# A change to a kernel

A Trainium2 kernel in Tile. Each change is traced through the code before it is run; then its result is given, and at the end why.

## The inputs

From the reference program:

~~~python
D_MODEL = 1024
BATCH = 1
SEQ = 512
DEPTH = 2
CTX_LEN = 256
GRID_W = 64
D_FF = 2816
N_MOD = 9
EPS = 1e-6
ROPE_BASE = 10000.0
Q_BLOCK = 128
MLA_HEADS = 8
MLA_NOPE = 64
MLA_ROPE = 32
MLA_V = 64
MLA_Q_LORA = 384
MLA_KV_LORA = 256
CONV_CH = 512
CONV_WIDTH = 31
HEAD_DIM = 64
GQA_HEADS = 8
GQA_KV_HEADS = 2
NA_HEADS = 8
WIN_H = 8
WIN_W = 16
EVEN_KV_COLS = MLA_KV_LORA + MLA_ROPE
EVEN_CONV_OFF = EVEN_KV_COLS + MLA_Q_LORA
EVEN_COLS = EVEN_CONV_OFF + 2 * CONV_CH
GQA_KV_W = GQA_KV_HEADS * HEAD_DIM
GQA_Q_W = GQA_HEADS * HEAD_DIM
NA_W = NA_HEADS * HEAD_DIM
ODD_KV_COLS = 2 * GQA_KV_W + 2 * NA_W
ODD_COLS = ODD_KV_COLS + GQA_Q_W + NA_W
MIX_OUT = MLA_HEADS * MLA_V + CONV_CH
kernel_name = "hybrid_conv_mla_gqa_natten_dit_block"
_drawn_inputs = setup_inputs
def setup_inputs(seed: int = 0) -> dict:
    key = jax.random.key(seed)
    k_x, k_c, k_ctx, k_cc, k_layers = jax.random.split(key, 5)
    inputs = {
        "x": jax.random.normal(k_x, (BATCH, SEQ, D_MODEL), jnp.float32),
        "c": jax.random.normal(k_c, (BATCH, D_MODEL), jnp.float32),
        "ctx": jax.random.normal(k_ctx, (BATCH, CTX_LEN, D_MODEL), jnp.float32),
        "c_ctx": jax.random.normal(k_cc, (D_MODEL,), jnp.float32),
    }
    layer_keys = jax.random.split(k_layers, DEPTH)
    for i in range(DEPTH):
        inputs.update(_layer_params(layer_keys[i], i))
    return inputs
def setup_inputs(seed=0):
    import zlib
    import numpy as np
    out = dict(_drawn_inputs(seed))
    spreads = {}
    factors = {'ctx': 3.265,
     'l0_mod_b': 3.49,
     'l0_ffn1_norm': 8.0,
     'l0_mix_norm': 8.0,
     'l0_mla_q_norm': 8.0,
     'l0_mla_w_uq': 3.418,
     'l0_mla_kv_norm': 8.0,
     'l0_mla_q_gain': 8.0,
     'l0_mla_k_gain': 8.0,
     'l0_conv_glu_b': 29.136,
     'l0_conv_dw_b': 30.141,
     'l0_conv_ln_g': 41.557,
     'l0_conv_ln_b': 38.529,
     'l0_ffn2_norm': 8.0,
     'l1_mod_b': 4.047,
     'l1_ffn1_norm': 8.0,
     'l1_mix_norm': 8.0,
     'l1_gqa_q_gain': 26.163,
     'l1_gqa_k_gain': 8.0,
     'l1_na_q_gain': 8.0,
     'l1_na_k_gain': 8.0,
     'l1_na_rpb': 57.869,
     'l1_ffn2_norm': 31.92}
    for name, (base, spread) in spreads.items():
        noise = np.random.default_rng([zlib.crc32(name.encode()), seed]).standard_normal(out[name].shape)
        drawn = base * np.exp(spread * noise) if base else spread * noise
        out[name] = __import__('jax').numpy.asarray(drawn.astype(out[name].dtype))
    for name, factor in factors.items():
        out[name] = (out[name] * factor).astype(out[name].dtype)
    return out
~~~

## The kernel

This version passes the check below. Parts that the changes do not touch are left out, as marked.

~~~python
from contextlib import ExitStack
import numpy as np
import concourse.bass as bass
import concourse.tile as tile
from concourse import mybir
F32 = mybir.dt.float32
F32R = mybir.dt.float32r
I32 = mybir.dt.int32
AF = mybir.ActivationFunctionType
ALU = mybir.AluOpType
AX = mybir.AxisListType
D = 1024
DFF = 2816
NF = DFF // 128
NL = 512
NC = 256
NT = NL + NC
EPS = 1e-6
CHUNKS = (8, 7, 7)
AREA = 1544
AREA_A = 1536
AREA_D = 1626
AREA_E = 1566
YW = NL + NC + 45
CW = NL + NC + 15
C1 = NL + 15
MLA_SCALE = 96.0 ** -0.5
HD_SCALE = 64.0 ** -0.5
NEG = -1.0e30
LNREG = ((0, 512, 0), (512, 768, C1))
PEC = (1, 3)
LN0 = 4
HI_ACT = True
LO_LATER = True
CONVHI = "pool"
KORD = (0, 1, 2, 5, 3, 4, 7, 6)
OSP = (38, 41, 44)
QNP = (0, 0, 0)
Q3 = 0
QN_E = lambda nc: nc.vector
PRE = ()
PRE1 = ()
NKE = lambda nc: nc.vector
OORD = (0, 1, 4, 2, 5, 3, 6, 7)
OSP1 = ((6, 4), (6, 7), (7, 2))
GS = 0
GT = 5
QTV = True
ROPE_E = lambda nc, i: nc.vector
LR, LT, LV = 2, 4, 7
ORD = "SLTXRHMUVB"
HD = 0
NLATE = 3
D0 = 4
RBD = 5
RBW = 1
EVQ = ((1, 3), (1, 2, 3, 4, 5), (1, 3))
NS0 = (0, 0, 1, 1)
EVB = (1, 1)
NQA = ()
RAWD = (0, 5)
BA = 1
SPLIT = (1, 1, 2, 4)
QUART = (3, 4, 6, 7)
QUART6 = (2, 4, 5, 6)
_COLS = {}
def _cols():
    if _COLS:
        return _COLS
    off = 0
    for name, n in (
        ("modb0", 72), ("modb1", 72), ("nrm0", 24), ("nrm1", 24), ("sel", 8),
        ("kvg", 2), ("qg", 3), ("gq96", 1), ("gk96", 1), ("glub", 8), ("dw", 124), ("dwb", 4),
        ("lng", 4), ("lnb", 4), ("gkr", 32), ("gqr", 32),
        ("gqq", 64), ("gqk", 64),
        ("ident", 128),
    ):
        _COLS[name] = (off, n)
        off += n
    _COLS["_n"] = (off, 0)
    return _COLS
class Kern:
    def __init__(self, tc, es, ins, out, dbg=None):
        self.tc = tc
        self.PTs, self.po = [], None
        self.pre = []
        self.cb = None
        self.HA = "D"
        self.nc = tc.nc
        self.I = ins
        self.out = out
        self.dbg = dbg or {}
        self.uid = 0
        self.pdn = 0
        pool = lambda n, b, **k: es.enter_context(tc.tile_pool(name=n, bufs=b, **k))
        const = pool("const", 1)
        self.wr = pool("wr", 2)
        self.mr = pool("mr", 2)
        self.ws = pool("ws", 3)
        self.tmp = pool("tmp", 8)
        self.cbp = pool("cbp", 1)
        self.st = pool("st", 8)
        self.sts = pool("sts", 24)
        self.psa = pool("psa", 2, space=bass.MemoryType.PSUM)
        self.psb = pool("psb", 1, space=bass.MemoryType.PSUM)
        self.pss = pool("pss", 2, space=bass.MemoryType.PSUM)
        nc = self.nc
        cols = _cols()
        self.sT = self.cbt()[:, 0:256].rearrange("p (k n) -> p k n", n=32)
        nc.sync.dma_start(self.sT, ins["cT"])
        nc.scalar.activation(self.sT, self.sT, AF.Silu)
        self.small = const.tile([128, cols["_n"][0]], F32, name="small")
        nc.scalar.dma_start(self.small, ins["small"])
        self.sl = pool("sl", 1)
        self.rb = const.tile([128, NT], F32, name="rb")
        self.acc = const.tile([128, NT], F32, name="acc")
        self.mod = [const.tile([128, 72, 2], F32, name=f"mod{i}") for i in range(2)]
        self.xs4 = const.tile([128, 32], F32, name="xs4")
        self.am = const.tile([128, 8, 2], F32, name="am")
        self.hg = const.tile([128, 8, 2], F32, name="hg")
        self.ones = const.tile([128, 128], F32, name="ones")
        nc.vector.memset(self.ones, 1.0)
        self.epst = const.tile([128, 1], F32, name="epst")
        nc.vector.memset(self.epst, EPS)
        self.identr = const.tile([128, 128], F32R, name="identr")
        nc.vector.tensor_copy(self.identr, self.col("ident"))
        self.gcomb = const.tile([128, 1], F32, name="gcomb")
        self.nagq = const.tile([128, 64], F32, name="nagq")
        self.evflip = 0
    def col(self, name):
        o, n = _cols()[name]
        return self.small[:, o:o + n]
    def nm(self, p):
        self.uid += 1
        return f"{p}{self.uid}"
    def area(self, tag):
        w = AREA_D if tag in ("D0", "D1") else AREA_E if tag[0] == "D" else AREA_A if tag[0] in "AE" else AREA
        return self.sl.tile([128, w], F32, name=self.nm(tag + "_"), tag=tag)
    def rows(self, tags, w, n=8, per=2):
        if isinstance(tags, str):
            tags = [tags + str(i) for i in range(4)]
        ts = [self.area(t) for t in tags[:(n + per - 1) // per]]
        return [ts[i // per][:, (i % per) * w:(i % per + 1) * w] for i in range(n)]
    def t768(self):
        return self.tmp.tile([128, CW + 1], F32, name=self.nm("t"), tag="t")[:, :NT]
    def cbt(self):
        return self.cbp.tile([128, 2048], F32, name=self.nm("cb"), tag="cb")
    def mt(self):
        return self.mr.tile([128, 1024], F32, name=self.nm("m"), tag="m")
    def stat(self, n):
        if n <= 8:
            return self.sts.tile([128, 8], F32, name=self.nm("sm"), tag="sm")[:, :n]
        return self.st.tile([128, 48], F32, name=self.nm("st"), tag="st")[:, :n]
    def pda(self):
        return self.psa.tile([128, 1024], F32, name=self.nm("pa"), tag="pa")
    def pdb(self):
        return self.psb.tile([128, 1024], F32, name=self.nm("pb"), tag="pb")
    def pd(self):
        self.pdn += 1
        return self.pdb() if self.pdn % 3 == 0 else self.pda()
    def p1(self):
        return self.pss.tile([128, 512], F32, name=self.nm("p1"), tag="p1")
    def mm(self, out, l, r, st, sp):
        self.nc.tensor.matmul(out, l.bitcast(F32R), r.bitcast(F32R), start=st, stop=sp)
    def mmf(self, out, l, r, st, sp):
        self.nc.tensor.matmul(out, l, r, start=st, stop=sp)
    def tt(self, o, a, b, op, e=None):
        (e or self.nc.vector).tensor_tensor(o, a, b, op=op)
    def stt(self, o, a, s, b, op0, op1):
        self.nc.vector.scalar_tensor_tensor(o, a, s, b, op0=op0, op1=op1)
    def raw(self, src, n):
        r = self.wr.tile([128, 1024], F32, name=self.nm("r"), tag="r")[:, :n]
        self.nc.sync.dma_start(r, src)
        return r
    def unit(self, src, n, pin=lambda i: i, r=None):
        r = self.raw(src, n) if r is None else r
        hi = self.ws.tile([128, 1024], F32R, name=self.nm("wh"), tag="wh")[:, :n]
        lo = self.ws.tile([128, 1024], F32R, name=self.nm("wl"), tag="wl")[:, :n]
        pin(self.nc.scalar.copy(hi, r))
        pin(self.nc.vector.tensor_tensor(lo, r, hi.bitcast(F32), op=ALU.subtract))
        return hi, lo
    def pcopy(self, o, a, s=1.0):
        self.nc.gpsimd.tensor_scalar(o, a, s, 1.0, op0=ALU.mult, op1=ALU.mult)
    def evac(self, o, a):
        self.evflip ^= 1
        if self.evflip:
            self.nc.scalar.copy(o, a)
        else:
            self.nc.vector.tensor_copy(o, a)
    def split(self, hi, lo, src, he="act"):
        hr = hi.bitcast(F32R)
        if he == "act":
            self.nc.scalar.copy(hr, src)
        elif he == "pool":
            self.pcopy(hr, src)
        else:
            self.nc.vector.tensor_copy(hr, src)
        self.tt(lo.bitcast(F32R), src, hi, ALU.subtract)
    def rstd(self, ss, n, inv_n, mul=None, pin=lambda i: i, bits=False):
        nc = self.nc
        v = self.stat(n)
        s = self.stat(n)
        r = self.stat(n)
        t = self.stat(n)
        if isinstance(inv_n, float):
            inv_n = [(lambda a: a, inv_n)]
        for sl, iv in inv_n:
            pin(nc.vector.tensor_scalar(sl(v), sl(ss), iv, EPS, op0=ALU.mult, op1=ALU.add))
        if bits:
            pin(nc.vector.tensor_scalar(s.bitcast(I32), v.bitcast(I32), 1, None, op0=ALU.logical_shift_right))
            pin(nc.vector.tensor_scalar(r.bitcast(I32), s.bitcast(I32), -1.0, float(0x5f3759df), op0=ALU.mult, op1=ALU.add))
        else:
            pin(nc.scalar.activation(s, v, AF.Sqrt))
            pin(nc.vector.reciprocal(r, s))
        for _ in range(3 if bits else 1):
            pin(nc.vector.scalar_tensor_tensor(t, r, -0.5, v, op0=ALU.mult, op1=ALU.mult))
            pin(nc.vector.tensor_tensor(t, t, r, op=ALU.mult))
            pin(nc.vector.scalar_tensor_tensor(r, t, 1.5, r, op0=ALU.add, op1=ALU.mult))
        if mul is not None:
            pin(nc.vector.tensor_scalar(r, r, mul, None, op0=ALU.mult))
        return r
    def rb_from_acc(self, inv_n, nt, t0=0):
        for f in self.rb_steps(inv_n, nt, lambda i: i, self.t768, t0):
            f()
# ... lines 225 to 229 left out
        def f0():
            c["ps"] = self.p1()
            for t in range(k):
                ts = slice(t0 + t * 128, t0 + (t + 1) * 128)
                pin(nc.tensor.matmul(c["ps"][:, t:t + 1], self.acc[:, ts], self.ones[:, 0:1], start=True, stop=True))
        def f1():
            r = self.rstd(c["ps"][:, :k], k, inv_n, None, pin, True)
            c["dg"] = buf()[:, :nt]
            pin(nc.vector.tensor_tensor(c["dg"].rearrange("p (t n) -> p t n", n=128), self.col("ident").unsqueeze(1).broadcast_to((128, k, 128)),
                                        r.unsqueeze(2).broadcast_to((128, k, 128)), op=ALU.mult))
        def f2(a, b):
            c[a] = self.p1()[:, 0:b - a]
            pin(nc.tensor.matmul(c[a], self.ones, c["dg"][:, a:b], start=True, stop=True))
        def f3(a, b):
            pin(nc.scalar.copy(self.rb[:, t0 + a:t0 + b], c[a]))
# ... lines 245 to 249 left out
    def mod_unit(self, both=False):
# ... lines 251 to 255 left out
        if both and k % 2:
            u = self.wr.tile([128, 1024], F32, name=self.nm("r"), tag="r")
        else:
            u = self.mr.tile([128, 1024], F32, name=self.nm("m"), tag="m")
        nc.sync.dma_start(u, self.I[f"modw{L}"][k * 128:(k + 1) * 128, m * 1024:(m + 1) * 1024])
        for c in range(4):
            nc.tensor.matmul(self.mps[32 * c:32 * c + 32, 0:256], self.sT[:, k, :], u[:, c * 256:(c + 1) * 256],
                             start=(k == 0), stop=(k == 7), tile_position=(0, 32 * c))
        self.mk += 1
        if self.mk < 8:
# ... lines 266 to 277 left out
    def mod_dve(self):
# ... lines 279 to 288 left out
        for v in range(nv):
            o = u
            if v < nv - 1:
                o = self.tmp.tile([128, CW + 1], F32, name=self.nm("t"), tag="t")[:, :512].bitcast(mybir.dt.bfloat16)
# ... lines 293 to 300 left out
    def mv(self, L, m):
        return 1 if L == 1 and m > 4 else 2
    def bg(self):
        if self.mq:
            self.mod_dve()
    def need(self, L, m):
        while (L, m) in self.mq:
            self.mod_dve()
    def set_am(self, L, j, m):
        g = self.col(f"nrm{L}")[:, j * 8:(j + 1) * 8].unsqueeze(2).broadcast_to((128, 8, 2))
        nv = self.mv(L, m)
        self.stt(self.am[:, :, :nv], self.mod[L][:, m * 8:(m + 1) * 8, :nv], 1.0, g[:, :, :nv], ALU.add, ALU.mult)
    def segs(self, lat_only):
        return ((0, NL, 0),) if lat_only else ((0, NL, 0), (NL, NT, 1))
    def sq_acc(self, d, b, a=0, pin=lambda i: i):
        x = self.xv[d][:, a:b]
        acc = self.acc[:, a:b]
        if d == 0:
            pin(self.nc.scalar.activation(acc, x, AF.Square))
        else:
            t = self.t768()[:, :b - a]
            pin(self.nc.scalar.activation(t, x, AF.Square))
            self.tt(acc, acc, t, ALU.add, self.nc.gpsimd)
# ... lines 324 to 333 left out
    def prep_rows(self, lat_only):
        W = 514 if lat_only else 770
        self.xh = self.rows("B", W)
        self.xl = self.rows("C", W)
    def prep_shift(self, L, m, lat_only):
        W = 514 if lat_only else 770
        sh = self.mod[L][:, m * 8:(m + 1) * 8, :]
        for d in range(8):
            sd = sh[:, d, 0:1].broadcast_to((128, 2)) if lat_only else sh[:, d, :]
            self.split(self.xh[d][:, W - 2:W], self.xl[d][:, W - 2:W], sd, "dve")
    def shift_cols(self, L, m):
        xs = self.xs4.rearrange("p (k s v) -> p k s v", k=8, s=2)
        self.split(xs[:, :, 0, :], xs[:, :, 1, :], self.mod[L][:, m * 8:(m + 1) * 8, :], "dve")
    def ffn(self, win, wout, lat_only, after, mid=None, late=None, fill=(), raws=(), split=None):
        nc = self.nc
        nt = NL if lat_only else NT
        W = nt + 2
# ... lines 351 to 360 left out
        off = 0
        d0 = 8 if split is None else D0
        if lat_only:
            v2 = lambda p: p.rearrange("p (b n) -> p b n", b=2)[:, :, :256]
# ... lines 365 to 395 left out
        def shifts():
            late[2]()
            for u, (wh, wl) in kept:
                for k in range(8):
                    ks = slice(k * 128, (k + 1) * 128)
                    self.mm(pt[u][:, 768:772], wh[:, ks], xs[:, k], k == 0, False)
                    self.mm(pt[u][:, 768:770], wl[:, ks], xs[:, k, 0:2], False, k == 7)
# ... lines 403 to 462 left out
    def set_hg(self, L, m, f):
        nv = self.mv(L, m)
        self.nc.vector.tensor_scalar(self.hg[:, :, :nv], self.mod[L][:, m * 8:(m + 1) * 8, :nv], f, None, op0=ALU.mult)
    def mix_rows(self):
        self.hh = self.rows("B", NT)
        self.hl = self.rows("C", NT)
# ... lines 469 to 478 left out
    def sweep(self, src, off, N, kper, tiles, first=None, mid=None):
        nd = (len(tiles) + 1) // 2
        pds = [self.pd() for _ in range(nd)]
        pt = [pds[i // 2][:, (i % 2) * 512:(i % 2) * 512 + N] for i in range(len(tiles))]
        kept = []
        def part(k, kn, w, ts_):
            wh, wl = w
            for kk in range(kn):
                ws = slice(kk * N, (kk + 1) * N)
                for t in ts_:
                    ts = slice(t * 128, (t + 1) * 128)
                    for j, (h, w) in enumerate(((self.hh, wh), (self.hl, wh), (self.hh, wl))):
                        self.mm(pt[t], h[k + kk][:, ts], w[:, ws], k + kk == 0 and j == 0, k + kk == 7 and j == 2)
        for k in range(0, 8, kper):
            kn = min(kper, 8 - k)
            kept.append((k, kn, self.unit(src[:, off + k * N:off + (k + kn) * N], kn * N)))
            part(*kept[-1], tiles[:first])
            if mid and k + kn == 4:
                mid()
        if first is not None:
            for a in kept:
                part(*a, tiles[first:])
        return pt
    def up_tile(self, ps, hi, lo, t, ws, c0, N):
        n = len(ws)
        ts = slice(t * 128, (t + 1) * 128)
        for k in range(n):
            wh, wl = ws[k]
            for j, (h, w) in enumerate(((hi, wh), (lo, wh), (hi, wl))):
                self.mm(ps[:, :N], h[k][:, ts], w[:, c0:c0 + N], k == 0 and j == 0, k == n - 1 and j == 2)
    def pin(self, ins):
        self.tc.keep_in_program_order(ins)
    def flow(self, items, wo, pre):
        nc = self.nc
        pin = self.pin
        st = {}
        later = []
        bias = {}
        put = []
        N = len(items)
        for i in range(N + LV):
            for o in ORD:
                if o == "B" and i + BA < N or o == "S" and i == 0:
                    for b in range(0 if o == "S" else i + BA, i + BA + (o == "B")):
                        if b not in bias:
                            bias[b] = items[b][4]() if len(items[b]) > 4 else None
                if o == "S" and i < N:
                    S, n = items[i][:2]
                    ps = S()
                elif o == "T" and LT <= i < N + LT:
                    P, _, m = st[i - LT]
                    pt = self.pdb()
                    for k in range(m // 128):
                        ks = slice(k * 128, (k + 1) * 128)
                        pin(nc.tensor.transpose(pt[:, ks], P[:, ks], self.col("ident")))
                    PT = self.t768()
                    pin(nc.scalar.copy(PT[:, :m], pt[:, :m]))
                    st[i - LT] = PT
                elif o == "R" and LR <= i < N + LR:
                    P, sm, m = st[i - LR]
                    ri = self.stat(1)
                    pin(nc.vector.reciprocal(ri, sm))
                    pin(nc.gpsimd.tensor_scalar(P[:, :m], P[:, :m], ri, 1.0, op0=ALU.mult, op1=ALU.mult))
                elif o == "M" and i < N:
                    if bias[i] is not None:
                        pin(nc.vector.tensor_tensor(ps[:, 0:256], ps[:, 0:256], bias.pop(i), op=ALU.add))
                    nm = self.stat(1)
                    pin(nc.vector.tensor_reduce(nm, ps[:, :n], axis=AX.X, op=ALU.max, negate=True))
                    P = self.t768()
                    sm = self.stat(1)
                    pin(nc.scalar.activation(P[:, :n], ps[:, :n], AF.Exp, bias=nm, accum_out=sm))
                    st[i] = (P, sm, n)
                elif o == "V" and i >= LV:
                    put.append(items[i - LV][2](st.pop(i - LV)))
                elif o == "H":
                    while len(put) > HD:
                        f = put.pop(0)
                        if f:
                            f()
                elif o == "L":
                    for f in later:
                        f()
                    later = []
                elif o == "U" and i in pre:
                    self.pre.append(self.unit(wo[len(self.pre)], 1024, pin))
                elif o == "X" and i < N:
                    later += [r for r in [f() for f in items[i][3]] if r]
        for f in later + put:
            if f:
                f()
    def pair_values(self, PT, second, col, v0, v1):
        self.PTs.append(PT)
        if not second:
            return
        if self.po is None:
            self.po = self.p1()
        n = len(v0)
        for kt in range(n):
            for i, v in enumerate((v0[kt], v1[kt])):
                self.pin(self.nc.tensor.matmul(self.po[i * 64:(i + 1) * 64, col:col + 128], v,
                                               self.PTs[i][:, kt * 128:(kt + 1) * 128], start=(kt == 0),
                                               stop=(kt == n - 1), tile_position=(0, i * 64)))
        self.PTs = []
    def put_heads(self, o, h, a, b, last):
        po = self.po[:, a:b]
        if last:
            self.po = None
        return lambda: self.put(o, h, po)
    def put(self, o, h, po):
        r = slice((h % 2) * 64, (h % 2) * 64 + 64)
        n = o.shape[-1] // 256
        ov = o.rearrange("p (a b n) -> p a b n", b=2, n=128)
        pv = po.rearrange("p (a n) -> p a n", a=n)
        self.pin(self.nc.vector.tensor_copy(ov[r, :, 0, :], pv[0:64]))
        self.pin(self.nc.vector.tensor_copy(ov[r, :, 1, :], pv[64:128]))
    def rope_tables(self, gname, cname, n, h):
        T = self.t768()[:, :4 * n * h].rearrange("p (i t j) -> p i t j", i=4, t=n)
        g = self.col(gname)
        tb = self.t768()[:, :2 * n * h]
        self.nc.sync.dma_start(tb, self.I[cname])
        cs, sn = (tb[:, i * n * h:(i + 1) * n * h].rearrange("p (t j) -> p t j", t=n) for i in range(2))
        g1 = g[:, :h].unsqueeze(1).broadcast_to((128, n, h))
        g2 = g[:, h:2 * h].unsqueeze(1).broadcast_to((128, n, h))
        for i, (a, b) in enumerate(((g1, cs), (g2, sn), (g1, sn), (g2, cs))):
            self.tt(T[:, i, :, :], b, a, ALU.mult)
        return T
    def conv_unit(self, c):
        nc = self.nc
        pp = []
        for gu in range(2):
            wh, wl = self.unit(self.I["wconv"][c * 2 + gu], 1024)
            p = self.pd()
            pp.append(p)
            for k in range(8):
                ks = slice(k * 128, (k + 1) * 128)
                for i, (w, x) in enumerate(((wh, self.hh), (wh, self.hl), (wl, self.hh))):
                    for a, b in ((0, 512), (512, 768)):
                        self.mm(p[:, a:b], w[:, ks], x[k][:, a:b], k == 0 and i == 0, k == 7 and i == 2)
        sg = self.t768()
        gb = self.col("glub")
        nc.scalar.activation(sg, pp[1][:, :768], AF.Sigmoid, bias=gb[:, 4 + c:5 + c])
        yl = self.yb[c][:, 15:527].rearrange("p (r w) -> p w r", r=8)
        self.stt(yl, pp[0][:, 0:512].rearrange("p (w r) -> p w r", r=8), gb[:, c:c + 1],
                 sg[:, 0:512].rearrange("p (w r) -> p w r", r=8), ALU.add, ALU.mult)
        self.stt(self.yb[c][:, 15 + C1:15 + C1 + NC], pp[0][:, 512:768], gb[:, c:c + 1], sg[:, 512:768], ALU.add, ALU.mult)
    def conv_fan(self, c, Y):
        nc = self.nc
        y = self.yb[c]
        n = CW + 28
        for s in range(4):
            for g in range(4):
                m = min(n, YW - s)
                e = (nc.sync, nc.scalar)[(s + g) % 2]
                e.dma_start(Y[g][32 * s:32 * s + 32, 0:m], y[32 * g:32 * g + 32, s:s + m])
    def conv_mm(self, c, Y):
        nc = self.nc
        wd = self.mt()
        nc.sync.dma_start(wd, self.I["wdw"][PEC.index(c)])
        p = self.pd()
        for j in range(8):
            for a, b, o in LNREG:
                for g in range(4):
                    nc.tensor.matmul(p[32 * g:32 * g + 32, a:b], wd[:, j * 128 + 32 * g:j * 128 + 32 * g + 32],
                                     Y[g][:, o + 4 * j:o + 4 * j + b - a], start=j == 0, stop=j == 7, tile_position=(0, 32 * g))
        for a, b, o in LNREG:
            nc.scalar.activation(self.cv[c][:, o:o + b - a], p[:, a:b], AF.Identity, bias=self.col("dwb")[:, c:c + 1])
    def conv_taps(self, c, lo, hi, pin=lambda i: i):
        nc = self.nc
        y = self.yb[c]
        cv = self.cv[c]
        dw = self.col("dw")[:, c * 31:(c + 1) * 31]
        for w in range(lo, hi):
            yw = y[:, w:w + CW]
            if w == 0:
                pin(nc.scalar.activation(cv, yw, AF.Identity, bias=self.col("dwb")[:, c:c + 1], scale=dw[:, 0:1]))
            else:
                pin(nc.vector.scalar_tensor_tensor(cv, yw, dw[:, w:w + 1], cv, op0=ALU.mult, op1=ALU.add))
    def conv_ln(self):
        nc = self.nc
        pin = self.pin
        cv = self.cv
        def centre(c):
            for a, b, o in LNREG:
                y = cv[c][:, o:o + b - a]
                pin(nc.vector.tensor_tensor(y, y, self.rb[:, a:b], op=ALU.add))
        def sq(c):
            t = self.acc if c == 0 else self.mt()
            for a, b, o in LNREG:
                pin(nc.scalar.activation(t[:, a:b], cv[c][:, o:o + b - a], AF.Square))
            if c:
                pin(nc.gpsimd.tensor_tensor(self.acc, self.acc, t[:, :NT], op=ALU.add))
        def scale(c):
            for a, b, o in LNREG:
                y = cv[c][:, o:o + b - a]
                pin(nc.vector.tensor_tensor(y, y, self.rb[:, a:b], op=ALU.mult))
        rb = self.rb_steps(1.0 / 512, NT, pin, self.mt)
        mm = lambda i: (rb[i](), rb[i + 1])[1]
        no = lambda: None
        st = [lambda c=c: (lambda: centre(c)) for c in range(4)]
        st += [f for c in range(4) for f in (lambda c=c: sq(c), no)]
        st += [no, lambda: mm(0), no, no, lambda: mm(2), no, lambda: mm(4), no]
        st += [lambda c=c: scale(c) for c in range(4)]
        return st
    def conv_act(self):
        nc = self.nc
        ops = []
        for c0, th, tl in ((0, "E0", "E1"), (2, "D2", "D3")):
            ss = []
            for c in (c0, c0 + 1):
                z = self.cv[c]
                s = self.t768()
                g = self.col("lng")[:, c:c + 1]
                bb = self.col("lnb")[:, c:c + 1]
                nc.scalar.activation(s[:, 0:512].rearrange("p (w r) -> p r w", r=8),
                                     z[:, 0:512].rearrange("p (r w) -> p r w", r=8), AF.Silu, bias=bb, scale=g)
                nc.scalar.activation(s[:, 512:768], z[:, C1:C1 + 256], AF.Silu, bias=bb, scale=g)
                ss.append(s)
            hi = self.rows([th], NT, 2)
            lo = self.rows([tl], NT, 2)
            for i in range(2):
                self.split(hi[i], lo[i], ss[i], CONVHI)
                ops.append((hi[i], lo[i]))
        return ops
    def even_mixer(self):
        nc = self.nc
        self.yb = self.rows(["D0", "D1"], YW, 4)
        self.cv = self.rows(["D2", "D3"], CW, 4)
        E0, E1, E2 = (self.area(n) for n in ("E0", "E1", "E2"))
        natB = [E0[:, 384 * t:384 * (t + 1)] for t in range(4)] + [E1[:, 384 * t:384 * (t + 1)] for t in range(2)]
        natA = [E1[:, 768 + 256 * t:1024 + 256 * t] for t in range(3)] + [E2[:, 256 * t:256 * (t + 1)] for t in range(3)]
        kr = E2[:, 768:960].rearrange("p (t n) -> p t n", t=6)
        Y = [self.area(n)[:, :CW + 28] for n in ("A0", "A1", "A2", "A3")]
        for a in Y:
            nc.gpsimd.memset(a[96:128, CW + 27:CW + 28], 0.0)
        for c in range(4):
            for a, b in ((0, 15), (527, 542), (YW - 15, YW)):
                nc.vector.memset(self.yb[c][:, a:b], 0.0)
        self.tt(self.gcomb[:, :], self.col("gq96"), self.col("gk96"), ALU.mult)
        pt = self.sweep(self.I["wA"], 0, 288, 3, range(6), 4)
        sA = self.stat(12)
        for t in range(6):
            nc.vector.tensor_copy(natA[t], pt[t][:, 0:256])
            nc.vector.tensor_copy(kr[:, t, :], pt[t][:, 256:288])
            junk = self.t768()
            nc.scalar.activation(junk[:, :256], pt[t][:, 0:256], AF.Square, accum_out=sA[:, 2 * t:2 * t + 1])
            nc.scalar.activation(junk[:, 256:288], pt[t][:, 256:288], AF.Square, accum_out=sA[:, 2 * t + 1:2 * t + 2])
        v2 = lambda a, i: a.rearrange("p (t i) -> p t i", i=2)[:, :, i]
        rA = self.rstd(sA, 12, [(lambda a: v2(a, 0), 1.0 / 256), (lambda a: v2(a, 1), 1.0 / 32)])
        for t in range(6):
            self.pcopy(natA[t], natA[t], rA[:, 2 * t:2 * t + 1])
        self.conv_unit(0)
        self.conv_unit(1)
        self.conv_fan(1, Y)
        self.conv_unit(2)
        self.conv_mm(1, Y)
        self.conv_unit(3)
        self.conv_fan(3, Y)
        pt = self.sweep(self.I["wB"], 0, 384, 2, range(6))
        sB = self.stat(6)
        for t in range(6):
            (nc.scalar.copy if EVB[0] else nc.vector.tensor_copy)(natB[t], pt[t])
            junk = self.t768()
            nc.scalar.activation(junk[:, :384], pt[t], AF.Square, accum_out=sB[:, t:t + 1])
        rB = self.rstd(sB, 6, 1.0 / 384)
        for t in range(6):
            nc.scalar.activation(natB[t], natB[t], AF.Copy, scale=rB[:, t:t + 1])
        self.conv_mm(3, Y)
        X = self.cbt()
        self.cb = None
        E3 = self.area("E3")
        wk = []
        for k, (hi, lo) in enumerate(((X[:, 0:1024], X[:, 1024:2048]), (E3[:, 0:1024], self.mt()))):
            r = self.raw(self.I["wukv"][k], 1024)
            self.split(hi, lo, r)
            wk.append((hi, lo))
        cq6 = self.rows("B", NT, 6)
        ck4 = self.rows(["B3", "C3"], NT, 4)
        ckh, ckl = ck4[:2], ck4[2:]
        cqh, cql = cq6[:3], cq6[3:]
        def lora_t(nat, hi, lo, n, gn):
            for k in range(n):
                p = self.pd()
                for t in range(6):
                    nc.tensor.transpose(p[:, t * 128:(t + 1) * 128], nat[t][:, k * 128:(k + 1) * 128], self.col("ident"))
                g = self.col(gn)[:, k:k + 1]
                nc.scalar.activation(hi[k].bitcast(F32R), p[:, :768], AF.Copy, scale=g)
                self.stt(lo[k].bitcast(F32R), p[:, :768], g, hi[k], ALU.mult, ALU.subtract)
        lora_t(natA, ckh, ckl, 2, "kvg")
        lora_t(natB, cqh, cql, 3, "qg")
        hv = lambda a: a.rearrange("p (h e) -> p h e", e=96)
        Ka = [self.area(n)[:, 0:1536] for n in ("A0", "A1", "A2")]
        K = [hv(a[:, i * 768:(i + 1) * 768]) for a in Ka for i in range(2)]
        h8 = lambda a: a.rearrange("p (h e) -> p h e", h=8)
        self.tt(kr, kr, v2(rA, 1).unsqueeze(2).broadcast_to((128, 6, 32)), ALU.mult)
        gk = self.col("gkr")
        self.tt(kr[:, 4:6, :], kr[:, 4:6, :], gk.unsqueeze(1).broadcast_to((128, 2, 32)), ALU.mult)
        T = self.rope_tables("gkr", "ropem", 4, 16)
        tm = [self.t768()[:, 0:64].rearrange("p (t j) -> p t j", t=4) for _ in range(4)]
        x1, x2 = kr[:, 0:4, 0:16], kr[:, 0:4, 16:32]
        for i, x in enumerate((x1, x2, x1, x2)):
            self.tt(tm[i], x, T[:, i, :, :], ALU.mult)
        self.tt(x1, tm[0], tm[1], ALU.subtract)
        self.tt(x2, tm[2], tm[3], ALU.add)
        for t in range(6):
            self.evac(K[t][:, :, 64:96], kr[:, t, :].unsqueeze(1).broadcast_to((128, 8, 32)))
        Qa = [self.area(n)[:, 0:1536] for n in ("E0", "E1", "C2")]
        Q = [hv(a[:, i * 768:(i + 1) * 768]) for a in Qa for i in range(2)]
        ws = [self.unit(self.I["wuq"][k], 768) for k in range(3)]
        T = self.rope_tables("gqr", "ropem", 4, 16)
        gq = self.col("gqr")
        for u in range(3):
            qp = Qa[u].rearrange("p (t h e) -> p t h e", t=2, e=96)
            qn, qr = qp[:, :, :, 0:64], qp[:, :, :, 64:96]
            sQ = self.stat(32)
            for i in range(2):
                t = u * 2 + i
                p = self.pda()
                self.up_tile(p, cqh, cql, t, ws, 0, 512)
                self.up_tile(p[:, 512:768], cqh, cql, t, ws, 512, 256)
                nc.scalar.copy(Q[t][:, :, 0:64], h8(p[:, 0:512]))
                nc.scalar.copy(Q[t][:, :, 64:96], h8(p[:, 512:768]))
                sq = self.t768()
                nc.scalar.activation(sq, p[:, 0:768], AF.Square)
                nc.vector.tensor_reduce(sQ[:, i * 8:i * 8 + 8], h8(sq[:, 0:512]), axis=AX.X, op=ALU.add)
                nc.vector.tensor_reduce(sQ[:, 16 + i * 8:24 + i * 8], h8(sq[:, 512:768]), axis=AX.X, op=ALU.add)
            rQ = self.rstd(sQ, 32, [(lambda a: a[:, 0:16], 1.0 / 64), (lambda a: a[:, 16:32], 1.0 / 32)], MLA_SCALE)
            rv = lambda a, n: a.rearrange("p (t h) -> p t h", t=2).unsqueeze(3).broadcast_to((128, 2, 8, n))
            self.tt(qr, qr, rv(rQ[:, 16:32], 32), ALU.mult)
            if u == 2:
                self.tt(qr, qr, gq.unsqueeze(1).unsqueeze(1).broadcast_to((128, 2, 8, 32)), ALU.mult)
                self.tt(qn, qn, rv(rQ[:, 0:16], 64), ALU.mult, nc.gpsimd if QNP[u] else None)
                continue
            tm = [self.t768()[:, 0:512].rearrange("p (t h s j) -> p t h s j", t=2, h=8, s=2) for _ in range(2)]
            for i in range(2):
                for s_ in range(2):
                    self.tt(tm[i][:, :, :, s_, :], qr[:, :, :, s_ * 16:s_ * 16 + 16],
                            T[:, 2 * i + s_, 2 * u:2 * u + 2, :].unsqueeze(2).broadcast_to((128, 2, 8, 16)), ALU.mult, ROPE_E(nc, i))
            self.tt(qr[:, :, :, 0:16], tm[0][:, :, :, 0, :], tm[0][:, :, :, 1, :], ALU.subtract)
            self.tt(qr[:, :, :, 16:32], tm[1][:, :, :, 0, :], tm[1][:, :, :, 1, :], ALU.add)
            self.tt(qn, qn, rv(rQ[:, 0:16], 64), ALU.mult, nc.gpsimd if QNP[u] else None)
        V = self.rows("C", 512, 6, 3)
        Kp = [a.rearrange("p (t h e) -> p t h e", t=2, e=96) for a in Ka]
        for t in range(6):
            i = t % 2
            p = self.pd()
            self.up_tile(p, ckh, ckl, t, wk, 0, 512)
            self.up_tile(p[:, 512:1024], ckh, ckl, t, wk, 512, 512)
            (nc.scalar.copy if EVB[1] else nc.vector.tensor_copy)(K[t][:, :, 0:64], h8(p[:, 0:512]))
            nc.scalar.copy(V[t], p[:, 512:1024])
            sq = self.t768()
            nc.scalar.activation(sq[:, 0:512], p[:, 0:512], AF.Square)
            if i == 0:
                sK = self.stat(16)
            nc.vector.tensor_reduce(sK[:, i * 8:i * 8 + 8], h8(sq[:, 0:512]), axis=AX.X, op=ALU.add)
            if i:
                rK = self.rstd(sK, 16, 1.0 / 64)
                kn = Kp[t // 2][:, :, :, 0:64]
                self.tt(kn, kn, rK.rearrange("p (t h) -> p t h", t=2).unsqueeze(3).broadcast_to((128, 2, 8, 64)), ALU.mult, QN_E(nc))
        for c in (0, 2):
            self.conv_taps(c, 0, 31)
        bufs = [self.rows(t, NT, 4) for t in (["B0", "B1"], ["B3", "C3"], ["E2", "E3"])]
        def quarter(h, j, pin=self.pin):
            kth, ktl, qth, qtl = (b[0:96, :] for b in bufs[h % 3])
            p = (self.p1() if pin == self.pin else self.pd())[0:96, 0:384]
            nat, hi, lo = (K, kth, ktl) if j < 2 else (Q, qth, qtl)
            t0 = (j % 2) * 3
            cs = slice(t0 * 128, t0 * 128 + 384)
            hi, lo = hi[:, cs], lo[:, cs]
            for t in range(3):
                pin(nc.tensor.transpose(p[:, t * 128:(t + 1) * 128], nat[t0 + t][:, h, :], self.col("ident")))
            g = self.gcomb[0:96, :] if j < 2 else self.ones[0:96, 0:1]
            if HI_ACT:
                pin(nc.scalar.activation(hi.bitcast(F32R), p, AF.Copy, scale=g))
            else:
                pin(nc.vector.tensor_scalar(hi.bitcast(F32R), p, g, None, op0=ALU.mult))
            f = lambda: pin(nc.vector.scalar_tensor_tensor(lo.bitcast(F32R), p, g, hi, op0=ALU.mult, op1=ALU.subtract))
            if pin == self.pin and LO_LATER:
                return f
            f()
        mu = self.pd()
        for a, b, o in LNREG:
            for c in range(4):
                nc.tensor.matmul(mu[:, a:b], self.ones, self.cv[c][:, o:o + b - a], start=c == 0, stop=c == 3)
        nc.scalar.activation(self.rb, mu[:, 0:NT], AF.Copy, scale=-1.0 / 512)
        for j in (2, 3, 0, 1):
            quarter(0, j, lambda i: i)
        ln = self.conv_ln()
        O = self.rows(["B2", "A3"], NT, 4)
        done = {}
        def osplit(j, pin=lambda i: i):
            if j < 2:
                if 0 not in orow:
                    orow[0] = self.rows(["E2", "E3"], NT, 4)
                hi, lo = orow[0][j], orow[0][2 + j]
            else:
                hi, lo = self.rows([("D0", "D1")[j - 2]], NT, 2)
            pin(nc.scalar.copy(hi.bitcast(F32R), O[j]))
            pin(nc.vector.tensor_tensor(lo.bitcast(F32R), O[j], hi, op=ALU.subtract))
            return hi, lo
        orow = {}
        def mk(h, t):
            gs, n = (((0, 512, 0), (512, 768, 512)), 768) if t < 4 else (((512, 768, 0),), 256)
            kt0, nk = (0, 6) if t < 4 else (4, 2)
            def S():
                kth, ktl, qth, qtl = (b[0:96, :] for b in bufs[h % 3])
                ts = slice(t * 128, (t + 1) * 128)
                s = self.pda()
                for j, (q, k) in enumerate(((qth, kth), (qtl, kth), (qth, ktl))):
                    for a, b, o in gs:
                        self.pin(nc.tensor.matmul(s[:, o:o + b - a], q[:, ts].bitcast(F32R), k[:, a:b].bitcast(F32R),
                                                  start=j == 0, stop=j == 2))
                return s
            def V_(PT):
                vs = [V[kt0 + kt][:, h * 64:(h + 1) * 64] for kt in range(nk)]
                self.pair_values(PT, t % 2, (t // 2) * 128, vs, vs)
                if t == 5:
                    return self.put_heads(O[h // 2], h, 0, 384, True)
            ex = []
            if Q3 and h == 0 and t == 0:
                ex.append(lambda: quarter(0, 3))
            if 1 <= t <= 4 and h < 7:
                ex.append(lambda: quarter(h + 1, t - 1))
            if h * 6 + t in OSP:
                ex.append(lambda: done.update({OSP.index(h * 6 + t): osplit(OSP.index(h * 6 + t), self.pin)}))
            if h * 6 + t >= LN0 and ln:
                ex.append(ln.pop(0))
            return S, n, V_, ex
        self.flow([mk(h, t) for h in range(8) for t in range(6)], self.I["wo0"], PRE)
        for f in ln:
            f = f()
            if f:
                f()
        ops = [osplit(j) if j not in done else done[j] for j in range(4)]
        return ops + self.conv_act()
    def rope_q(self, x, T, nh):
        tm = [self.t768()[:, 0:nh * 32].rearrange("p (h j) -> p h j", h=nh) for _ in range(4)]
        x1, x2 = x[:, :, 0:32], x[:, :, 32:64]
        e = (self.nc.vector, self.nc.gpsimd, self.nc.vector, self.nc.gpsimd)
        for i, y in enumerate((x1, x2, x1, x2)):
            self.tt(tm[i], y, T[i].unsqueeze(1).broadcast_to((128, nh, 32)), ALU.mult, e[i])
        self.tt(x1, tm[0], tm[1], ALU.subtract)
        self.tt(x2, tm[2], tm[3], ALU.add, self.nc.gpsimd)
    def head_stats(self, src, dst, sq, nh):
        self.nc.scalar.activation(sq[:, :nh * 64], src, AF.Square)
        self.nc.vector.tensor_reduce(dst, sq[:, :nh * 64].rearrange("p (h e) -> p h e", h=nh), axis=AX.X, op=ALU.add)
    def odd_mixer(self):
        nc = self.nc
        A0, A1, D2, D3, E2, E3 = (self.area(n) for n in ("A0", "A1", "D2", "D3", "E2", "E3"))
        h8 = lambda a: a.rearrange("p (h e) -> p h e", h=8)
        cq = [h8(A0[:, 512 * t:512 * (t + 1)]) for t in range(3)] + [h8(A1[:, 0:512])]
        ck = A1[:, 512:1280].rearrange("p (t h e) -> p t h e", t=6, h=2)
        nkr = [self.area(n)[:, 0:1536] for n in ("A2", "A3")]
        nk = [h8(a[:, 512 * t:512 * (t + 1)]) for a in nkr for t in range(3)]
        nqr = [D2[:, 0:1536], D3[:, 0:512]]
        nv = self.rows(["D0", "D1"], 512, 6, 3)
        nq = [h8(D2[:, 512 * t:512 * (t + 1)]) for t in range(3)] + [h8(D3[:, 0:512])]
        cv = D3[:, 512:1280].rearrange("p (t n) -> p t n", t=6)
        bias = self.rows(["E0", "E1"], 384, 8, 4)
        v64 = E2[:, 0:1536].rearrange("p (t n) -> p t n", t=3)
        X = self.cbt()
        self.cb = None
        tms = [X[:, i * 256:(i + 1) * 256] for i in range(3)]
        cnt = []
        mask = E3[:, 0:1024].rearrange("p (b y) -> p b y", b=4)
        nc.scalar.dma_start(mask, self.I["mask"].rearrange("p (b y) -> p b y", b=4))
        for h in range(8):
            nc.scalar.dma_start(bias[h], self.I["rpbT"][:, h * 384:(h + 1) * 384])
        W = self.I["wodd"]
        hv = lambda a, n: a.rearrange("p (h e) -> p h e", h=n)
        pt = self.sweep(W, 0, 512, 2, range(4))
        sq_ = self.stat(32)
        for t in range(4):
            (nc.scalar.copy if t in EVQ[0] else nc.vector.tensor_copy)(cq[t], hv(pt[t], 8))
            self.head_stats(pt[t], sq_[:, t * 8:(t + 1) * 8], self.t768(), 8)
        pt = self.sweep(W, 4096, 256, 4, range(6))
        sk_ = self.stat(12)
        for t in range(6):
            nc.vector.tensor_copy(ck[:, t], hv(pt[t][:, 0:128], 2))
            nc.scalar.copy(cv[:, t], pt[t][:, 128:256])
            self.head_stats(pt[t][:, 0:128], sk_[:, t * 2:(t + 1) * 2], self.t768(), 2)
        rq = self.rstd(sq_, 32, 1.0 / 64, HD_SCALE)
        rk = self.rstd(sk_, 12, 1.0 / 64)
        T = self.rope_tables("gqk", "ropeh", 4, 32)
        self.tt(ck, ck, rk.rearrange("p (t h) -> p t h", t=6).unsqueeze(3).broadcast_to((128, 6, 2, 64)), ALU.mult)
        for t in range(4):
            self.rope_q(ck[:, t], [T[:, i, t, :] for i in range(4)], 2)
        self.tt(ck[:, 4:6], ck[:, 4:6], self.col("gqk").unsqueeze(1).unsqueeze(1).broadcast_to((128, 2, 2, 64)), ALU.mult)
        T = self.rope_tables("gqq", "ropeh", 4, 32)
        for t in range(4):
            self.tt(cq[t], cq[t], rq[:, t * 8:(t + 1) * 8].unsqueeze(2).broadcast_to((128, 8, 64)), ALU.mult)
            self.rope_q(cq[t], [T[:, i, t, :] for i in range(4)], 8)
        tb = self.t768()[:, :128]
        nc.sync.dma_start(tb, self.I["nag"])
# ... lines 972 to 998 left out
        def gq_split(h, pin):
            if h == 0:
                gk[0] = self.mr.tile([128, 1024], F32R, name=self.nm("m"), tag="m")
                gk[0], gk[1] = gk[0][:, 0:512], gk[0][:, 512:1024]
            elif h > 1:
                gk[h] = self.ws.tile([128, 1024], F32R, name=self.nm("wh"), tag="wh")[:, 0:512]
# ... lines 1005 to 1009 left out
            def f():
                for ts, x in xs:
                    pin(nc.vector.tensor_tensor(pv[:, ts, 1, :], x, pv[:, ts, 0, :].bitcast(F32), op=ALU.subtract))
            return f
        def gq_T(h, pin):
            p = self.p1()
            for t in range(4):
                pin(nc.tensor.transpose(p[:, t * 128:(t + 1) * 128].bitcast(F32R), gk[h][:, t * 128:(t + 1) * 128], self.identr))
            return lambda: pin((nc.vector.tensor_copy if QTV else nc.scalar.copy)(QT[h % 2].bitcast(F32R), p))
        for h in range(2):
            gq_split(h, plain)()
        KH, KL, QT = [], [], []
# ... lines 1022 to 1041 left out
        P_ = self.pin
# ... lines 1043 to 1051 left out
        def na_split(h, j):
            if j == 0:
                pk[h] = [self.mr.tile([128, 1024], F32, name=self.nm("m"), tag="m") for _ in range(2)]
# ... lines 1055 to 1078 left out
        def mkg(h, t):
            g = h // 4
            def S():
                s = self.pda()
                q = QT[h % 2][:, t * 128:(t + 1) * 128]
                for j, k in enumerate((KH[g], KL[g])):
                    for a, b in ((0, 512), (512, 768)):
                        self.pin(nc.tensor.matmul(s[:, a:b], q.bitcast(F32R), k[:, a:b].bitcast(F32R), start=j == 0, stop=j == 1))
                return s
            def V_(PT):
                vs = [cv[:, kt, g * 64:(g + 1) * 64] for kt in range(6)]
                self.pair_values(PT, t % 2, (t // 2) * 128, vs, vs)
                if t == 3:
                    return self.put_heads(Og[h // 2], h, 0, 256, False)
            return S, 768, V_
        WS = (0, 64, 192, 256)
# ... lines 1095 to 1097 left out
            def values(ws):
                lat = [nv[ws // 128 + j] if ws % 128 == 0 else v64[:, ws // 128 + j, :] for j in range(2)]
                return [v[:, c] for v in lat + [nv[4], nv[5]]]
            def S():
                kb, q0, q1 = kqs[h % 2]
                s = self.pda()
                for a, o in ((WS[b], 0), (512, 256)):
                    for j in range(2):
                        self.pin(nc.tensor.matmul(s[:, o:o + 256], (q0, q1)[j][:, b * 128:(b + 1) * 128].bitcast(F32R),
                                                  kb[:, a:a + 256].bitcast(F32R), start=j == 0, stop=j == 1))
                return s
            def B():
                tm = tms[len(cnt) % 3]
                cnt.append(0)
                self.pin(nc.gpsimd.tensor_tensor(tm, bias[h][:, y0:y0 + 256], mask[:, b, :], op=ALU.add))
                return tm
            def V_(PT):
                self.pair_values(PT, b % 2, 256 + (b // 2) * 128, values(WS[b - b % 2]), values(WS[b - b % 2 + 1]))
                if b == 3:
                    return self.put_heads(On[h // 2], h, 256, 512, True)
# ... lines 1118 to 1135 left out
        def add(it, ex):
            items.append((it[0], it[1], it[2], ex) + tuple(it[3:]))
        L = lambda f, *a: (lambda: f(*a))
# ... lines 1139 to 1185 left out
    def dump(self, name):
        if name in self.dbg:
            for d in range(8):
                self.nc.gpsimd.dma_start(self.dbg[name][:, d, :self.xv[d].shape[-1]], self.xv[d])
    def build(self):
        nc = self.nc
        I = self.I
# ... lines 1193 to 1205 left out
        def shift0():
            self.shift_cols(0, 0)
            self.prep_shift(0, 0, False)
        for L in range(2):
            last = L == 1
            nt = NL if last else NT
            def gate(m):
                self.need(L, m)
                self.set_hg(L, m, 0.5)
            def spill(d, segs=self.segs(False)):
                for a, b, v in segs:
                    self.sq_acc(d, b, a)
                    if not (last and v):
                        nc.gpsimd.dma_start(I["xs"][:, d, a:b], self.xv[d][:, a:b])
            segs = self.segs(False)
            def halves(d, v):
                spill(d, segs[v:v + 1])
                if v and d == RBD:
                    self.rb_from_acc(1.0 / D, NL)
                    self.mix_rows()
# ... lines 1226 to 1229 left out
            def ready():
                self.need(L, 4)
                self.need(L, 3)
                self.set_am(L, 1, 4)
# ... lines 1234 to 1243 left out
            def after_mix(d):
                self.prep(d, last)
                self.sq_acc(d, nt)
            self.mix_out(I[f"wo{L}"], ops, L, last, after_mix)
            self.dump(f"mx_{L}")
            def mid2():
                if not last:
                    self.need(1, 1)
                    self.set_am(1, 0, 1)
                    self.need(1, 0)
                    self.prep_rows(False)
                    self.prep_shift(1, 0, False)
            def after2(d):
                if last:
                    nc.scalar.dma_start(self.out[:, d, :], self.xv[d])
                else:
                    self.prep(d, False)
                    self.sq_acc(d, NT)
# ... lines 1262 to 1264 left out
def _units(w):
    n = w.shape[1] // 128
    return np.ascontiguousarray(w.reshape(-1, 128, n, 128).transpose(2, 1, 0, 3).reshape(n, 128, -1))
def _win(w):
    w = w.reshape(8, 128, 2, NF, 128)
    return np.ascontiguousarray(w.transpose(3, 2, 1, 0, 4).reshape(NF * 2, 128, 1024))
def _wout(w):
    w = w.reshape(NF, 128, 8, 128)
    o, f0 = [], 0
    for n in CHUNKS:
        for d in range(8):
            o.append(w[f0:f0 + n, :, d].transpose(1, 0, 2).reshape(-1))
        f0 += n
    return np.concatenate(o)
def _rows(w):
    return np.ascontiguousarray(w.reshape(8, 128, -1).transpose(1, 0, 2).reshape(128, -1))
def _pp(v):
    return np.ascontiguousarray(v.reshape(-1, 128).T)
def _rope_perm(n):
    return np.concatenate([np.arange(0, n, 2), np.arange(1, n, 2)])
def _rope(dim):
    t = np.arange(NL)
    n = dim // 4
    inv = (np.float32(10000.0) ** (-np.arange(n, dtype=np.float32) / np.float32(n))).astype(np.float32)
    row = (t // 64).astype(np.float32)
    col = (t % 64).astype(np.float32)
    ang = np.concatenate([row[:, None] * inv, col[:, None] * inv], axis=-1).astype(np.float32)
    lay = lambda a: np.ascontiguousarray(_perm(a).reshape(4, 128, -1).transpose(1, 0, 2).reshape(128, -1).astype(np.float32))
    return lay(np.cos(ang)), lay(np.sin(ang))
def _perm(a):
    return a.reshape(8, 64, -1).transpose(1, 0, 2).reshape(NL, -1)
def _rpb_table(rpb):
    H = rpb.shape[0]
    T = np.zeros((128, H, 48, 8), rpb.dtype)
    pad = np.zeros((H, 15, 63), rpb.dtype)
    pad[:, :, 16:47] = rpb
    for c in range(16):
        for r in range(8):
            T[c * 8 + r] = pad[:, 7 - r:15 - r, 15 - c:63 - c].transpose(0, 2, 1)
    return T.reshape(128, -1)
def _mask():
    m = np.full((128, 4, 32, 8), NEG, np.float32)
    st = (0, 8, 24, 32)
    for b in range(4):
        for c in range(16):
            col = 16 * b + c
            s = min(max(col - 8, 0), 48) - st[b]
            m[c * 8:(c + 1) * 8, b, s:s + 16, :] = 0.0
    return m.reshape(128, -1)
# ... lines 1314 to 1327 left out
    def put(name, v):
        o, n = cols[name]
        small[:v.shape[0] if v.ndim == 2 else 128, o:o + n] = v
# ... lines 1331 to 1390 left out
def build(nc, arrays, dbg=()):
    ins = {}
    for n, v in arrays.items():
        ins[n] = nc.dram_tensor("in_" + n, v.shape, mybir.dt.from_np(v.dtype), kind="ExternalInput").ap()
    out = nc.dram_tensor("out_0", (128, 8, NL), F32, kind="ExternalOutput").ap()
    ins["xs"] = nc.dram_tensor("xs", (128, 8, NT), F32).ap()
    dg = {n: nc.dram_tensor("dbg_" + n, (128, 8, NT), F32, kind="ExternalOutput").ap() for n in dbg}
# ... lines 1398 to 1411 left out
~~~

## The check

Each version is built for the chip and then run in the instruction-level simulator with its race detector on. The run must end, and the outputs must be finite and agree with the reference within bounds. A version can fail by a data race, a semaphore race, a deadlock, NaN or inf, wrong values, a read of memory that it has not written, or a refusal by the build. The simulator fills memory that was never written with NaN and refuses most reads of bytes that still belong to an earlier tile. Tile gives a tile its slot at its first write; tiles of one tag take their slots in the order in which the code first writes them, while other ready work may be reordered; a deadlock over slots is found when the kernel is built. The race detector takes semaphore waits and drains, with what follows from them, as order. Queue order serves between TensorE's matmuls and transposes, except in the row-tile case below; on another engine it does not order a compute instruction's write after an earlier compute instruction's read, whatever the distance. It also counts as data races, when nothing orders them, two engines on one PSUM bank and 32-partition quadrant, reads included; two matmuls from different row tiles of one tiling mode into one bank and quadrant; and two Pool instructions in which different Q7 cores both read or both write the same 16 partitions, the cores being counted from each operand's start partition. A wait on an engine's compute instruction covers its earlier compute instructions. Most reads of SBUF or PSUM bytes last written under another tensor's name are refused, padding included.

## Change 1, to the kernel above

~~~diff
--- before.py
+++ after.py
@@ -51,8 +51,8 @@
 ORD = "SLTXRHMUVB"
 HD = 0
 NLATE = 3
-D0 = 4
-RBD = 5
+D0 = 3
+RBD = 3
 RBW = 1
 EVQ = ((1, 3), (1, 2, 3, 4, 5), (1, 3))
 NS0 = (0, 0, 1, 1)
@@ -630,16 +630,16 @@
                 m = min(n, YW - s)
                 e = (nc.sync, nc.scalar)[(s + g) % 2]
                 e.dma_start(Y[g][32 * s:32 * s + 32, 0:m], y[32 * g:32 * g + 32, s:s + m])
-    def conv_mm(self, c, Y):
+    def conv_mm(self, c, Y, n=8):
         nc = self.nc
         wd = self.mt()
         nc.sync.dma_start(wd, self.I["wdw"][PEC.index(c)])
         p = self.pd()
-        for j in range(8):
+        for j in range(n):
             for a, b, o in LNREG:
                 for g in range(4):
                     nc.tensor.matmul(p[32 * g:32 * g + 32, a:b], wd[:, j * 128 + 32 * g:j * 128 + 32 * g + 32],
-                                     Y[g][:, o + 4 * j:o + 4 * j + b - a], start=j == 0, stop=j == 7, tile_position=(0, 32 * g))
+                                     Y[g][:, o + 4 * j:o + 4 * j + b - a], start=j == 0, stop=j == n - 1, tile_position=(0, 32 * g))
         for a, b, o in LNREG:
             nc.scalar.activation(self.cv[c][:, o:o + b - a], p[:, a:b], AF.Identity, bias=self.col("dwb")[:, c:c + 1])
     def conv_taps(self, c, lo, hi, pin=lambda i: i):
@@ -730,8 +730,8 @@
         self.conv_unit(1)
         self.conv_fan(1, Y)
         self.conv_unit(2)
+        self.conv_unit(3)
         self.conv_mm(1, Y)
-        self.conv_unit(3)
         self.conv_fan(3, Y)
         pt = self.sweep(self.I["wB"], 0, 384, 2, range(6))
         sB = self.stat(6)
@@ -742,7 +742,7 @@
         rB = self.rstd(sB, 6, 1.0 / 384)
         for t in range(6):
             nc.scalar.activation(natB[t], natB[t], AF.Copy, scale=rB[:, t:t + 1])
-        self.conv_mm(3, Y)
+        self.conv_mm(3, Y, 4)
         X = self.cbt()
         self.cb = None
         E3 = self.area("E3")
@@ -834,8 +834,8 @@
                 rK = self.rstd(sK, 16, 1.0 / 64)
                 kn = Kp[t // 2][:, :, :, 0:64]
                 self.tt(kn, kn, rK.rearrange("p (t h) -> p t h", t=2).unsqueeze(3).broadcast_to((128, 2, 8, 64)), ALU.mult, QN_E(nc))
-        for c in (0, 2):
-            self.conv_taps(c, 0, 31)
+        for c, w in ((0, 0), (2, 0), (3, 16)):
+            self.conv_taps(c, w, 31)
         bufs = [self.rows(t, NT, 4) for t in (["B0", "B1"], ["B3", "C3"], ["E2", "E3"])]
         def quarter(h, j, pin=self.pin):
             kth, ktl, qth, qtl = (b[0:96, :] for b in bufs[h % 3])
~~~

### Trace

1. The diff, in order.
 - `D0` 4→3 and `RBD` 5→3: `D0` sets `d0` in `ffn`. `RBD` sets the row at which `halves` calls `rb_from_acc(1.0 / D, NL)` and `mix_rows()` (tags B, C, buffers acc and rb).
 - `conv_mm` gains `n=8`: trip count of j and the `stop` flag. Touches a pd PSUM tile, a tile of tag m, Y, cv[c].
 - `conv_unit(3)` moves ahead of `conv_mm(1, Y)`: order of pd tiles, and yb[3].
 - `conv_mm(3, Y, 4)`: four trips for channel 3.
 - The taps loop becomes `((0, 0), (2, 0), (3, 16))`: adds `conv_taps(3, 16, 31)` on VectorE, over yb[3], cv[3] and dw.

2. `D0` and `RBD`. Printed: `d0 = 8 if split is None else D0` and `if v and d == RBD: self.rb_from_acc(1.0 / D, NL)`. Could the latent sum in acc be incomplete at d = 3? That depends on the order in which `ffn` calls `halves`, and those lines are left out. The old pair has RBD one above D0; the new pair has them equal. If rows from d0 up come latent first and then context, row 3 with v = 1 would come after every latent row. The printed lines show no failure here, and nothing more can be settled.

3. `conv_mm` with the default n = 8, channel 1. `start=j == 0` and `stop=j == n - 1` give 0 and 7, so nothing changes. PEC is (1, 3), so `PEC.index(1)` is 0. This call is identical to before.

4. `conv_unit(3)` before `conv_mm(1, Y)`. Does any operand lose its writer? `conv_unit(3)` writes `self.yb[3]` from hh, hl and wconv units 6 and 7, and none of those depends on Y. `conv_fan(1, Y)` still precedes both and `conv_mm(1)` still precedes `conv_fan(3, Y)`. So the second fan overwrites Y only after channel 1 has been read, an order Tile's dependencies carry. yb[3] is written before `conv_fan(3)` reads it. Closed for data.

5. PSUM slots for that move. `conv_unit` draws two pd tiles, `conv_mm` one. In the old order the three draws were mm(1), u3 first, u3 second; now they are u3 first, u3 second, mm(1). In total three draws either way, so `pdn % 3` after the block is the same. Tag pa has two slots and pb one, so any three consecutive draws fit together. Each tile is evacuated by the ACT or DVE lines of its own call. No cycle over slots appears.

6. `conv_mm(3, Y, 4)`, tap count. Y rows hold four shifts s = 0..3 in 32-row groups: `Y[g][32 * s:32 * s + 32, 0:m], y[32 * g:32 * g + 32, s:s + m]`. Trip j reads columns from `o + 4 * j`, so it covers taps 4j..4j+3. j = 0 gives 0..3, j = 1 gives 4..7, j = 3 gives 12..15. Taps 0..15 are done. `stop` falls on j = 3, the last trip. `conv_taps(3, 16, 31)` runs w = 16..30, fifteen taps, so all 31 are covered once. The bias enters through the Identity activation only. The arithmetic of the wanted columns is right.

7. Columns that `conv_mm` writes in cv[3]. LNREG is `((0, 512, 0), (512, 768, C1))` with C1 = 527. The only writes are `self.cv[c][:, o:o + b - a]`: columns 0..511 and 527..782. Columns 512..526, fifteen of them, receive nothing.

8. Columns that `conv_taps` reads in cv[3]. `pin(nc.vector.scalar_tensor_tensor(cv, yw, dw[:, w:w + 1], cv, op0=ALU.mult, op1=ALU.add))` takes the whole row cv of CW = 512 + 256 + 15 = 783 columns as second tensor input. The first trip is w = 16. So it reads 0..782, including 512..526. Did some line write those fifteen columns first?
 - The `w == 0` branch, `pin(nc.scalar.activation(cv, yw, AF.Identity, ...))`, writes all 783 columns. It serves channels 0 and 2, which start at 0. Channel 3 starts at 16, so it never runs for this row.
 - The memsets of `even_mixer` fill `self.yb[c]` at 0..14, 527..541 and 798..812, and Y's last column. None targets cv.
 - `self.cv = self.rows(["D2", "D3"], CW, 4)` makes new tiles through `area`, which writes nothing. cv[3] is the second half of D3, so the hole is D3 columns 1295..1309.
 - `conv_ln` and `conv_act` come later, and touch only LNREG columns, which is why the hole was harmless when channel 3 came wholly from `conv_mm`.
 Hence the first trip of channel 3 reads sixty bytes per partition never written under this tile's name.

9. What the read meets. The slot of tag D3 may have served an earlier tile in `ffn`, whose lines are left out; then the bytes still belong to that tile and the read is refused. If the slot is fresh, they hold NaN from the fill and are memory never written. Both are the same fault. Would NaN reach an output? The statement is elementwise along the free dimension, and the `mu` matmuls, `centre`, `sq`, `scale` and the Silu lines read columns 0..511 and 527..782 only. So the NaN would stay in the hole; the fault is the read itself.

10. Remaining operands of the added taps. yw spans w..w+782, at w = 30 to 812, inside YW = 813, all written by `conv_unit(3)` and the memsets. `dw[:, w:w + 1]` is column 93 + w of a 124-wide table, at most 123. All operands are fp32 in SBUF with start partition 0, so the same-quadrant advice the Trainium skill gives for two SBUF inputs on VectorE is kept. Order against ACT's write of cv[3] comes from Tile.

11. Forecast. The certain fault is step 8: on every schedule the first VectorE tap for channel 3 reads cv[3] columns 512..526 without a writer. The `D0`/`RBD` question rests on left-out lines and ranks below it. The version should fail with a read of unwritten or stale bytes, with a NaN report as the less likely label.

Verdict before the run: it reads memory that it has not written, or goes out of bounds (chance of passing: 4 in 100).

### Result

The version read memory that it had not written, or went out of bounds.

~~~text
RuntimeError: Attempt to read data for sbuf tensor D3_615_4942 (id: 549) accessed memory that's potentially conflicting with
  - D3_30_194 (line 138, 
~~~

## Trying a fix

Step 8 found this fault. The read is under `D3_615_4942` (id 549); `D3_30_194`, to which line 138 belongs before the message is cut, fits step 9's earlier tile. The repair writes `self.cv[3][:, 512:C1]`; one memset before the taps keeps the changed split of taps.

~~~diff
--- before.py
+++ after.py
@@ -835,4 +835,5 @@
                 kn = Kp[t // 2][:, :, :, 0:64]
                 self.tt(kn, kn, rK.rearrange("p (t h) -> p t h", t=2).unsqueeze(3).broadcast_to((128, 2, 8, 64)), ALU.mult, QN_E(nc))
+        nc.vector.memset(self.cv[3][:, 512:C1], 0.0)
         for c, w in ((0, 0), (2, 0), (3, 16)):
             self.conv_taps(c, w, 31)
~~~

The memset writes the fifteen missing columns; with the two regions of `conv_mm` all 783 columns of `cv[3]` then have a writer. It comes after the first writes of the D3 tile, so slot order is unchanged, and Tile orders it before the tap. No later printed line uses the hole's result. The remaining risk is a hidden fault in the `D0` and `RBD` shift, whose lines are partly left out; the build and the first layer's start already got past it, which makes a pass likely. Chance of passing: 88 in 100.

The patched version passed the check.

The pass confirms that the memset cures the fault for the check; the patched version was not run on a chip. It keeps the whole change and gives up nothing beyond one VectorE memset. The forecast's "No later printed line uses the hole's result" is false: taps 17 to 30 of channel 3 read those columns again. "Got past it" claimed too much for `D0` and `RBD`, whose values are compared only after the run; the pass settles that.

## Why change 1 failed

The deciding rule comes from the stated check: most reads of SBUF or PSUM bytes last written under another tensor's name are refused, and for this VectorE read it holds whether or not the values matter. An instruction that updates a whole row in place therefore needs a writer for each column of it. Before the change channel 3 came wholly from `conv_mm`, and nothing read the gap between its two regions.

On a chip. Only the checker objects to this; by the code and the pages no harm to the result on a chip follows (not run).

The trace in hindsight. The forecast of the trace was right. Step 8 decided it, by listing every writer of `cv[3]`. The recounts hold: 783 columns per row, 1295 to 1309 in D3, sixty bytes, taps 0 to 15 plus 16 to 30, `dw` column 123, `yb` column 812. The result settles step 9's open alternative: the slot had served an earlier tile. Step 2 rested on left-out lines of `ffn`; the patched version keeps `D0 = 3` and `RBD = 3` and passes, so that doubt ends for the simulator. Step 6 took the layout of `wdw` as given, since its host lines are left out; the agreement with the reference bears it out.

To carry over. When an accumulation is moved partway from region-wise writes to whole-row read-modify-write instructions, check that every column which the whole-row steps read has been written before the first of them, gaps between regions included, be it by the region-wise writes or by another line.
